# A change to a kernel

A Trainium2 kernel in Tile. Each change is traced through the code before it is run; then its result is given, and at the end why.

## The inputs

From the reference program:

~~~python
D_MODEL = 1024
BATCH = 1
SEQ = 1024
DEPTH = 1
D_S5 = 512
S5_GROUP = 16
S5_GROUPS = D_S5 // S5_GROUP
S5_STATE = 64
D_HY = 512
HY_ORDER = 2
HY_SHORT = 3
HY_BANDS = 16
HY_EMB = 1 + 2 * HY_BANDS
HY_HIDDEN = 64
HY_FAST_DECAY = math.log(1e-2) / 0.3
HY_SLOW_DECAY = math.log(1e-2) / 1.5
N_DIRS = 2
N_BRANCH = 2
D_FF = -(-8 * D_MODEL // (3 * 256)) * 256
D_IN = D_S5 + (HY_ORDER + 1) * D_HY + N_BRANCH * D_MODEL
EPS = 1e-6
kernel_name = "hybrid_s5_hyena_gated_encoder_block"
~~~

The reference program's inputs, by name, type and shape:

~~~text
x: float32 [1, 1024, 1024]
c: float32 [1, 1024]
ada_w: float32 [1, 1024, 6144]
ada_b: float32 [1, 6144]
norm1_g: float32 [1, 1024]
norm2_g: float32 [1, 1024]
w_in: float32 [1, 1024, 4096]
s5_lam_re: float32 [1, 2, 32, 64]
s5_lam_im: float32 [1, 2, 32, 64]
s5_log_step: float32 [1, 2, 32]
s5_b_re: float32 [1, 2, 32, 64, 16]
s5_b_im: float32 [1, 2, 32, 64, 16]
s5_c_re: float32 [1, 2, 32, 16, 64]
s5_c_im: float32 [1, 2, 32, 16, 64]
s5_d: float32 [1, 512]
s5_glu_w: float32 [1, 512, 512]
s5_glu_b: float32 [1, 512]
hy_conv_w: float32 [1, 3, 1536]
hy_conv_b: float32 [1, 1536]
hy_ffn_w1: float32 [1, 33, 64]
hy_ffn_b1: float32 [1, 64]
hy_ffn_w2: float32 [1, 64, 64]
hy_ffn_b2: float32 [1, 64]
hy_ffn_w3: float32 [1, 64, 2048]
hy_ffn_b3: float32 [1, 2048]
hy_freq: float32 [1, 64]
hy_decay: float32 [1, 2048]
hy_bias: float32 [1, 2, 512]
w_branch_a: float32 [1, 512, 1024]
w_branch_b: float32 [1, 512, 1024]
w_out: float32 [1, 1024, 1024]
ffn_w_gu: float32 [1, 1024, 5632]
ffn_w_down: float32 [1, 2816, 1024]
final_g: float32 [1024]
~~~

## The kernel

This version passes the check below. Parts that the changes do not touch are left out, as marked.

~~~python
from contextlib import ExitStack
import numpy as np
import concourse.bass as bass
import concourse.tile as tile
from concourse import mybir
F32 = mybir.dt.float32
F32R = mybir.dt.float32r
I32 = mybir.dt.int32
ACTF = mybir.ActivationFunctionType
ALU = mybir.AluOpType
PSUM = bass.MemoryType.PSUM
DRAM = bass.MemoryType.DRAM
L = 1024
P = 128
MAGIC = 12582912.0
TWO_PI = 6.283185307179586
# ... lines 17 to 91 left out
        tt = (slot + s_).astype(np.float32)
# ... lines 93 to 109 left out
def split(E, src, hi, lo, lo_eng=None):
    E.nc.scalar.copy(hi, src)
    (lo_eng or E.nc.vector).tensor_tensor(out=lo, in0=src, in1=bc(hi), op=ALU.subtract)
def mm3(E, out, lhs, rhs, start, stop, shared=False):
    n = len(lhs)
    for i in range(n):
        (lh, ll), (rh, rl) = lhs[i], rhs[i]
        first, last = start and i == 0, stop and i == n - 1
        E.nc.tensor.matmul(out=out, lhsT=lh, rhs=rh, start=first, stop=False, skip_group_check=shared)
        E.nc.tensor.matmul(out=out, lhsT=lh, rhs=rl, start=False, stop=False, skip_group_check=shared)
        E.nc.tensor.matmul(out=out, lhsT=ll, rhs=rh, start=False, stop=last, skip_group_check=shared)
def rooms(pool, suffix=""):
    at = pool if callable(pool) else lambda tag: pool
    return lambda tag, shape, name=None, dt=F32, bufs=1: \
        at(tag + suffix).tile(shape, dt, tag=tag + suffix, name=name or tag, bufs=bufs)
# ... lines 125 to 161 left out
def emit_filters(E):
    nc, d = E.nc, E.d
    sp = lambda: ps.tile([P, 2, 256], F32, tag="sp", name="sp", bufs=3)
    with ExitStack() as ctx:
        fp = ctx.enter_context(E.tc.tile_pool(name="flt", bufs=1, reuse_waits="tile"))
        ps = ctx.enter_context(E.tc.tile_pool(name="flt_ps", bufs=2, space=PSUM, reuse_waits="tile"))
        for o in range(2):
            for hf in range(2):
                cs = slice(256 * hf, 256 * hf + 256)
# ... lines 171 to 195 left out
                ET = fp.tile([P, 8, 256], F32, tag="E", name="ET")
# ... lines 197 to 234 left out
def fold(E, room, Tc, Ts):
    nc = E.nc
    V, GP = nc.vector, nc.gpsimd
    one = Ts is Tc
    parts = {"even": [], "odd": []}
    if not one:
        for s in parts:
            hl = [room(t, [P, 2, 4, 256], t + s, F32R) for t in ("fh", "fl")]
# ... lines 243 to 258 left out
        GP.tensor_tensor(out=w[:, 2], in0=q[:, 0], in1=q[:, 1], op=ALU.subtract)
        GP.tensor_tensor(out=w[:, 3], in0=q[:, 0], in1=q[:, 1], op=ALU.add)
# ... lines 261 to 265 left out
        GP.tensor_tensor(out=w[:, 2], in0=q[:, 0], in1=q[:, 1], op=ALU.add)
        GP.tensor_tensor(out=w[:, 3], in0=q[:, 0], in1=q[:, 1], op=ALU.subtract)
# ... lines 268 to 297 left out
def transform(E, out, offs, rhs, start, stop, shared=False):
# ... lines 299 to 304 left out
        E.nc.tensor.matmul(out=out, lhsT=c32(E, offs[i]), rhs=rhs[i][0], start=start and i == 0,
                           stop=stop and i == n - 1, skip_group_check=shared)
# ... lines 307 to 327 left out
        pt = sp()
# ... lines 329 to 335 left out
def combine_even(E, room, inv, product):
# ... lines 337 to 350 left out
    G = [room("g", [P, 2, 256], "G", bufs=4) for _ in range(2)]
# ... lines 352 to 368 left out
def combine_odd(E, room, inv, g, ce, so, y):
    V = E.nc.vector
    for i, z in enumerate((so, ce[:, 3::-1])):
        U, W = inv("U"), inv("W")
# ... lines 373 to 376 left out
        for out, own, other, t in ((z[:, 0:2], U, W, T_NTAN), (z[:, 3:1:-1], W, U, T_TAN)):
            V.tensor_tensor(out=out, in0=own, in1=out, op=ALU.add)
            tmp = room("t2", [P, 2, 256], "tw", bufs=2)
# ... lines 380 to 384 left out
    E.nc.gpsimd.tensor_tensor(out=y[:, 7:3:-1], in0=ce, in1=so, op=ALU.subtract)
# ... lines 386 to 402 left out
def long_conv(E, room, inv, sp, T, o, hf, out):
    parts = fold(E, room, T, T)
    yield
    def even(ft):
# ... lines 407 to 422 left out
def hyena_half(E, room, ps, hf):
# ... lines 424 to 426 left out
    sp = lambda name="sp": ps.tile([P, 2, 256], F32, tag=f"sp{hf}", name=name)
    T, x1 = slots("T"), room("x", [P, 8, 256], "x1")
# ... lines 429 to 438 left out
    for th in range(2):
# ... lines 440 to 450 left out
    out, left = {}, dict(enumerate(gens))
# ... lines 452 to 460 left out
def emit_hyena(E, fill):
    nc, d = E.nc, E.d
    with ExitStack() as ctx:
# ... lines 464 to 466 left out
        ps = ctx.enter_context(E.tc.tile_pool(name="hy_ps", bufs=1, space=PSUM, reuse_waits="tile"))
        E.c32 = E.dft.tile([P, A5T_OFF], F32, tag="hi", name="c32")
        E.c32t = E.dft.tile([P, NCONST - A5T_OFF], F32, tag="lo", name="c32t")
# ... lines 470 to 474 left out
        with E.tc.high_priority(E.tc.cur_priority - at):
            for th in range(2):
                for i in range(4):
                    hl = [h0_tile(E, i, k, th) for k in range(2)]
# ... lines 479 to 487 left out
def cmul(E, pool, out, a, b, shape, tag, eng=None, conj=False):
    eng = eng or E.nc.vector
    for k, op in enumerate((ALU.add, ALU.subtract) if conj else (ALU.subtract, ALU.add)):
        t = [pool.tile(shape, F32, tag=f"{tag}{i}", name=f"{tag}{i}") for i in range(2)]
        pairs = ((a[0], b[0]), (a[1], b[1])) if k == 0 else ((a[1], b[0]), (a[0], b[1]))
        for i in range(2):
            eng.tensor_tensor(out=t[i], in0=pairs[i][0], in1=pairs[i][1], op=ALU.mult)
        eng.tensor_tensor(out=out[k], in0=t[0], in1=t[1], op=op)
def s5_params(E, op, sp, ps):
    nc, d = E.nc, E.d
    V = nc.vector
    G = 32
# ... lines 500 to 508 left out
    def tt(a, b, op=ALU.mult, out=None):
# ... lines 510 to 522 left out
    def exp_parts(x):
# ... lines 524 to 530 left out
        tt(q, r2, out=q)
        tt(q, r, ALU.add, out=q)
        ts(k, 127.0, 8388608.0, ALU.add, ALU.mult, out=k)
        ki = sp.tile([P, G], I32, tag="ki", name="ki")
# ... lines 535 to 538 left out
    def load_t(name):
        raw = sp.tile([G, P], F32, tag="raw", name="raw", bufs=2)
        for s in range(2):
            nc.sync.dma_start(out=raw[:, 64 * s:64 * s + 64], in_=d[name][0, s])
        pt = ps.tile([P, G], F32, tag="tt", name="ptr", bufs=2)
        nc.tensor.transpose(pt, raw, E.ident[0:G, 0:G])
        o = new()
        nc.scalar.copy(o, pt)
# ... lines 547 to 549 left out
    for s in range(2):
        nc.sync.dma_start(out=ls[64 * s:64 * s + 64], in_=d["s5_log_step"][0, s:s + 1].to_broadcast([64, G]))
    sc, e = exp_parts(ls)
    step = tt(sc, e)
    tt(step, sc, ALU.add, out=step)
# ... lines 555 to 558 left out
    tt(em1, sc, ALU.add, out=em1)
    th = tt(lim, step)
# ... lines 561 to 565 left out
    h2 = tt(h, h)
    s = horner(h2, SIN_C)
    tt(s, h2, out=s)
    stt(s, 1.0, h, ALU.add, ALU.mult, out=s)
    cc = horner(h2, COS_C)
    tt(cc, h2, out=cc)
# ... lines 572 to 579 left out
    tt(den, t, ALU.add, out=den)
    V.reciprocal(den, den)
    cre, cim = new(), new()
    tt(num, lre, out=cre)
    tt(aim, lim, out=t)
    tt(cre, t, ALU.add, out=cre)
    tt(cre, den, out=cre)
    tt(aim, lre, out=cim)
    tt(num, lim, out=t)
    tt(cim, t, ALU.subtract, out=cim)
    tt(cim, den, out=cim)
    r8 = tt(mag, mag)
    tt(r8, r8, out=r8)
    tt(r8, r8, out=r8)
# ... lines 594 to 597 left out
    wl = ts(th, 1.0 / TWO_PI)
    u8 = (ts(tt(s, s), -2.0, 1.0, ALU.mult, ALU.add), stt(s, 2.0, cc, ALU.mult, ALU.mult))
    for _ in range(3):
        sq = (new(), new())
        cmul(E, sp, sq, u8, u8, [P, G], "u8t")
        u8 = sq
    pw = [sp.tile([P, 9, G], F32, name=f"pw{i}") for i in range(2)]
# ... lines 605 to 608 left out
    for m in (1, 2, 4):
        b = [pw[i][:, m:m + 1].to_broadcast([P, m, G]) for i in range(2)]
        cmul(E, sp, [pw[i][:, m + 1:2 * m + 1] for i in range(2)], [pw[i][:, 1:m + 1] for i in range(2)], b,
             [P, m, G], f"pwt{m}_")
    ec = [op.tile([P, 9, G], F32, name=f"ec{i}") for i in range(2)]
    eb = [op.tile([P, 8, G], F32, name=f"eb{i}") for i in range(2)]
    f, b = slice(0, 64), slice(64, 128)
    ebt = [sp.tile([P, 8, G], F32, name=f"ebt{i}") for i in range(2)]
    for i in range(2):
        nc.scalar.copy(ec[i][f], pw[i][f])
        nc.scalar.copy(ec[i][b, 0], pw[i][b, 0])
        nc.scalar.copy(ec[i][b, 1:9], pw[i][b, 8:0:-1])
        nc.scalar.copy(ebt[i][f], pw[i][f, 7::-1])
        nc.scalar.copy(ebt[i][b], pw[i][b, 0:8])
    cmul(E, sp, eb, ebt, [x.unsqueeze(1).to_broadcast([P, 8, G]) for x in u8], [P, 8, G], "ebm", conj=True)
    keep = op.tile([P, 5, G], F32, name="s5keep")
    for i, a in enumerate((cre, cim, r8, w, wl)):
        nc.gpsimd.tensor_copy(keep[:, i], a)
    return (keep[:, 0], keep[:, 1]), keep[:, 2], keep[:, 3], keep[:, 4], ec, eb
def emit_s5(E, before):
    nc, d = E.nc, E.d
    V, GP = nc.vector, nc.gpsimd
    f, b = slice(0, 64), slice(64, 128)
    with ExitStack() as ctx:
        op = ctx.enter_context(E.tc.tile_pool(name="s5k", bufs=1, reuse_waits="tile"))
        ps = ctx.enter_context(E.tc.tile_pool(name="s5_ps", bufs=1, space=PSUM, reuse_waits="tile"))
        cs = op.tile([P, 8], F32, name="cs2")
        nc.scalar.activation(out=cs, in_=E.pf[:, PF_C:PF_C + 8], func=ACTF.Silu)
        nc.vector.tensor_copy(E.cs, cs)
        j8 = op.tile([P, 1, P], F32, name="j8")
        nc.sync.dma_start(out=j8[:, 0], in_=d["c_j8"])
        with E.tc.tile_pool(name="s5p", bufs=1, reuse_waits="tile") as pp:
            coef, r8, wh, wl, ec, eb = s5_params(E, op, pp, ps)
            before()
        sp = ctx.enter_context(E.tc.tile_pool(name="s5", bufs=1, reuse_waits="tile"))
# ... lines 644 to 648 left out
        V.tensor_copy(diag, E.ident[0:64, 0:16])
        for g in range(1, 4):
            V.tensor_tensor(out=diag, in0=diag, in1=E.ident[0:64, 16 * g:16 * g + 16], op=ALU.add)
        bz = [op.tile([P, 640], F32, name=f"bz{k}") for k in range(2)]
        W = P + 2
        xs = [op.tile([P, 4, W], F32, name=f"xs{k}") for k in range(2)]
        rd = op.tile([P, 4, W], F32, name="rd")
        for t in bz + xs + [rd]:
            GP.memset(t, 0.0)
        T = lambda tag, shape=None, bufs=1: sp.tile(shape or [P, 4, P], F32, tag=tag, name=tag, bufs=bufs)
        beside = E.dft.tile([P, 4, 4, P], F32, tag="ax", name="beside")
        for q in range(8):
            gs = slice(4 * q, 4 * q + 4)
            B4 = lambda ap, n: ap[:, gs].unsqueeze(2).to_broadcast([P, 4, n])
            braw = [T(f"braw{i}", [P, 4, 16], 2) for i in range(2)]
            craw = [T(f"craw{i}", [64, P], 2) for i in range(2)]
            for s in range(2):
                r = slice(64 * s, 64 * s + 64)
                for i, n in enumerate(("re", "im")):
                    nc.sync.dma_start(out=braw[i][r], in_=d["s5_b_" + n][0, s, gs].rearrange("g p c -> p g c"))
                    nc.sync.dma_start(out=craw[i][:, r], in_=d["s5_c_" + n][0, s, gs].rearrange("g c p -> (g c) p"))
            e4 = lambda ap, n, m: ap[:, :, gs].rearrange("p t g -> p g t").unsqueeze(3).to_broadcast([P, 4, n, m])
            b4 = lambda ap, n, m: ap.unsqueeze(2).to_broadcast([P, 4, n, m])
            pt = ps.tile([P, 2, 64], F32, tag="tt", name="tc", bufs=2)
            for i in range(2):
                nc.tensor.transpose(pt[:, i], craw[i], E.ident[0:64, 0:64])
            ct = T("ct", [P, 2, 64])
            nct = T("nct", [P, 2, 64])
            nc.scalar.copy(ct, pt)
            nc.scalar.mul(nct, pt, -1.0)
            cv = lambda ap, i: ap[:, i].rearrange("p (g c) -> p g c", g=4)
            CC = [T(f"cc{i}", [P, 4, 9, 16], 2) for i in range(2)]
            sh = [P, 4, 9, 16]
            for k, (c_, sgn) in enumerate(((ct, ALU.subtract), (nct, ALU.add))):
                tmp = [T(f"rt{i}", sh) for i in range(2)]
                for i in range(2):
                    V.tensor_tensor(out=tmp[i], in0=b4(cv(c_, i), 9, 16), in1=e4(ec[i ^ k], 9, 16), op=ALU.mult)
                V.tensor_tensor(out=CC[k], in0=tmp[0], in1=tmp[1], op=sgn)
            Bb = [T(f"bb{i}", [P, 4, 16], 2) for i in range(2)]
            cmul(E, sp, Bb, braw, [B4(coef[0], 16), B4(coef[1], 16)], [P, 4, 16], "bt", GP)
            Bw = [T(f"bw{i}", [P, 4, 8, 16]) for i in range(2)]
            cmul(E, sp, Bw, [b4(x, 8, 16) for x in Bb], [e4(x, 8, 16) for x in eb], [P, 4, 8, 16], "wt", GP)
            BT = []
            for i in range(2):
                pt = ps.tile([P, 4, P], F32, tag="tt", name="tt", bufs=2)
                for g in range(4):
                    nc.tensor.transpose(pt[:, g], Bw[i][:, g].rearrange("p t c -> p (t c)"), E.ident)
                bt = T(f"BT{i}")
                nc.scalar.copy(bt, pt)
                BT.append(bt)
            for k in range(2):
                for s in range(2):
                    r = slice(64 * s, 64 * s + 64)
                    o = bz[k][r, 64 * s:64 * s + 576].rearrange("p (q x) -> p q x", x=144)[:, :, 0:16]
                    nc.scalar.copy(o, Bb[k][r])
            kp = ps.tile([P, 9, 16], F32, tag="tt", name="kp", bufs=2)
            for g in range(4):
                for k in range(2):
                    nc.tensor.matmul(out=kp, lhsT=bz[k][:, P * g:P * g + P], rhs=CC[k][:, g],
                                     start=(g == 0 and k == 0), stop=(g == 3 and k == 1))
            Kt = T("Kt", [P, 9, 16])
            kb = T("kb", [64, 16])
            nc.scalar.copy(Kt, kp)
            nc.scalar.copy(kb, kp[b, 0])
            V.scalar_tensor_tensor(out=kb, in0=diag, scalar=dcol[:, q:q + 1], in1=kb, op0=ALU.mult, op1=ALU.add)
            V.tensor_tensor(out=Kt[f, 0], in0=kp[f, 0], in1=kb, op=ALU.add)
            line = E.klines[gs].rearrange("g c x -> (g c) x")
            nc.sync.dma_start(out=line[:, 112:240], in_=Kt[f, 0:8].rearrange("p i c -> p (i c)"))
            nc.sync.dma_start(out=line[:, 0:112], in_=Kt[b, 2:9].rearrange("p i c -> p (i c)"))
            D = T("D", bufs=2)
            for t in range(8):
                nc.sync.dma_start(out=D[16 * t:16 * t + 16],
                                  in_=E.klines[gs, :, 16 * (7 - t):16 * (7 - t) + P].rearrange("g c x -> c g x"))
            U = T("U", bufs=2)
            nc.sync.dma_start(out=U, in_=E.uS[gs].rearrange("g t c j -> (t c) g j"))
            J = lambda ap: ap[:, gs].unsqueeze(2).to_broadcast([P, 4, P])
            ph, kk, co, si = T("ph"), T("phk"), T("cos"), T("sin")
            for g in range(4):
                nc.scalar.activation(out=ph[:, g], in_=j8[:, 0], func=ACTF.Copy, scale=col(wh, 4 * q + g))
            V.tensor_scalar(out=kk, in0=ph, scalar1=MAGIC, scalar2=None, op0=ALU.add)
            V.scalar_tensor_tensor(out=ph, in0=kk, scalar=MAGIC, in1=ph, op0=ALU.subtract, op1=ALU.subtract)
            for g in range(4):
                V.scalar_tensor_tensor(out=ph[:, g], in0=j8[:, 0], scalar=col(wl, 4 * q + g), in1=ph[:, g],
                                       op0=ALU.mult, op1=ALU.subtract)
# ... lines 733 to 738 left out
            nc.scalar.copy(rd[:, :, 1:P + 1], J(r8))
            bu = []
            for i in range(2):
                pt = ps.tile([P, 4, P], F32, tag=f"bu{i}", name=f"bu{i}")
                for g in range(4):
                    nc.tensor.matmul(out=pt[:, g], lhsT=BT[i][:, g], rhs=U[:, g], start=True, stop=True)
                bu.append(pt)
            for i, sgn in ((0, ALU.add), (1, ALU.subtract)):
                p = [T(f"rt{k}") for k in range(2)]
                V.tensor_tensor(out=p[0], in0=bu[i], in1=co, op=ALU.mult)
                V.tensor_tensor(out=p[1], in0=bu[1 - i], in1=si, op=ALU.mult)
                V.tensor_tensor(out=xs[i][:, :, 1:P + 1], in0=p[0], in1=p[1], op=sgn)
            S = [T(f"S{i}", [P, 4, W]) for i in range(2)]
            fl = lambda ap: ap.rearrange("p g j -> p (g j)")
            n = 4 * W
            for i in range(2):
                o, r, x = fl(S[i]), fl(rd), fl(xs[i])
# ... lines 756 to 759 left out
            M = [T(f"M{i}") for i in range(2)]
            for i, sgn, eng in ((0, ALU.subtract, V), (1, ALU.add, GP)):
                p = [beside[:, 2 * (q % 2) + k] if i else T(f"rt{k}") for k in range(2)]
# ... lines 763 to 766 left out
            for g in range(4):
                for k in range(2):
                    nc.tensor.matmul(out=yp[:, g], lhsT=CC[k][:, g, 1:9].rearrange("p i c -> p (i c)"), rhs=M[k][:, g],
                                     start=k == 0, stop=False)
                nc.tensor.matmul(out=yp[:, g], lhsT=D[:, g], rhs=U[:, g], start=False, stop=True)
            z = T("z")
            nc.scalar.copy(z, yp)
            nc.sync.dma_start(out=E.zS[q // 2][4 * (q % 2):4 * (q % 2) + 4].rearrange("g t c j -> (t c) g j"), in_=z)
def emit_consts(E, cp):
    nc, d = E.nc, E.d
    E.ident = cp.tile([P, P], F32, name="ident")
    nc.sync.dma_start(out=E.ident, in_=d["c_ident"])
    E.ones = cp.tile([P, P], F32, name="ones")
    nc.vector.memset(E.ones, 1.0)
def emit_dft(E, cp):
    nc, d = E.nc, E.d
    E.tab = cp.tile([P, 64], F32, name="tab")
    nc.sync.dma_start(out=E.tab, in_=d["c_tab"])
    E.dft_hi, E.dft_lo = (E.dft.tile([P, A5T_OFF], F32R, tag=n, name="dft_" + n) for n in ("hi", "lo"))
# ... lines 786 to 789 left out
def load_setup(E, fp):
    nc, d = E.nc, E.d
    first = fp.tile([11, P], F32, name="first")
    rows = E.wp.tile([P, P], F32, tag="wf", name="rows", bufs=2)
    nc.vector.memset(rows, 0.0)
    nc.sync.dma_start(out=first[PF_C:PF_C + 8], in_=d["c"].rearrange("a (r p) -> (a r) p", p=P))
    for off, name in ((PF_FB, "hy_ffn_b1"), (PF_FB + 1, "hy_ffn_b2"), (PF_FR, "hy_freq")):
        nc.sync.dma_start(out=first[off:off + 1].rearrange("a (s c) -> a s c", s=2),
                          in_=d[name].unsqueeze(1).to_broadcast([1, 2, 64]))
# ... lines 799 to 808 left out
    for s in range(2):
        r = slice(64 * s, 64 * s + 64)
        nc.sync.dma_start(out=w2[r, r], in_=d["hy_ffn_w2"][0])
    E.rows, E.mlp_in = (first, rows), (feat, w1, w2)
def emit_setup(E, cp):
    nc = E.nc
    E.pf, E.pk = (cp.tile([P, n], F32, name=f"pk{n}") for n in (11, P))
    for rows, out in zip(E.rows, (E.pf, E.pk)):
        n = rows.shape[0]
        pt = E.mm.tile([P, n], F32, tag="mm", name="pkp")
        nc.tensor.transpose(pt, rows, E.ident[0:n, 0:n])
        nc.vector.tensor_copy(out, pt)
    E.cs = cp.tile([P, 8], F32, name="cs")
    nc.scalar.activation(out=E.cs, in_=E.pf[:, PF_C:PF_C + 8], func=ACTF.Silu)
    E.mod = cp.tile([P, 4, 8], F32, name="mod")
def emit_ada(E, chunks, sums, loads):
    nc = E.nc
    for q in chunks:
        for hf in range(2):
            acc = sums()
            for k in range(8):
# ... lines 830 to 832 left out
                if k == 0:
                    nc.vector.tensor_scalar(out=acc, in0=w, scalar1=col(E.cs, 0), scalar2=None, op0=ALU.mult)
                elif k % 2:
                    nc.scalar.mul(w, w, col(E.cs, k))
                    nc.gpsimd.tensor_tensor(out=acc, in0=acc, in1=w, op=ALU.add)
                else:
                    nc.vector.scalar_tensor_tensor(out=acc, in0=w, scalar=col(E.cs, k), in1=acc,
# ... lines 840 to 849 left out
def emit_ada_end(E, psum, chunks, room):
    nc = E.nc
    for n, q in enumerate(chunks):
        acc = room(n)
        nc.sync.dma_start(out=acc, in_=E.acc[q - 2])
        if q in (2, 5):
            pt = psum.tile([P, L], F32, tag="mm", name="modr")
# ... lines 857 to 860 left out
        else:
            mod_columns(E, q, acc, psum, E.mod[:, q - 1], E.pk[:, PK_N2:PK_N2 + 8] if q == 4 else None)
def mod_columns(E, q, acc, psum, out, gain=None):
    nc = E.nc
    pt = psum.tile([P, 8], F32, tag="mm", name="modp")
# ... lines 866 to 870 left out
def sum_sq(E, x, junk, out):
    E.nc.scalar.activation(out=junk, in_=x, func=ACTF.Square, accum_out=out)
def inv_rms(E, ss, n=1):
# ... lines 874 to 884 left out
    pt = psum.tile([P, 4, P], F32, tag=tag, name="xT")
    for i in range(4):
        E.nc.tensor.matmul(out=pt[:, i], lhsT=xs[i][:, P * k:P * k + P], rhs=dg[:, i], start=True, stop=True)
# ... lines 888 to 891 left out
        E.nc.vector.tensor_scalar(out=dg[:, i], in0=E.ident, scalar1=col(r, i), scalar2=None, op0=ALU.mult)
    return dg
def load_w(E, ap, kt=8, cols=P, tile=None):
    nc = E.nc
    f = E.wp.tile([P, kt, cols], F32, tag="wf", name="wf", bufs=2)
# ... lines 897 to 908 left out
        E.nc.sync.dma_start(out=w, in_=src)
# ... lines 910 to 913 left out
        w = [E.h0.tile([P, 2, 256], F32, tag=f"{'hl'[i % 2]}{i // 2 + 2 * n - 12}", name="aw") for i in range(4)]
    m = 8 // len(w)
    for i, t in enumerate(w):
        E.nc.sync.dma_start(out=t, in_=src[:, m * i:m * i + m])
    return lambda k: w[k // m][:, k % m]
def emit_mod1(E, ap, ps, blocks):
# ... lines 920 to 922 left out
    row = ap.tile([1, L], F32, name="scrow")
# ... lines 924 to 942 left out
    pt = ps.tile([P, 16], F32, tag="mcol", name="mcol")
# ... lines 944 to 958 left out
        E.nc.sync.dma_start(out=x, in_=E.d["x"][0, P * t:P * t + P])
        E.x8.append(x)
def emit_stats1(E, th):
    ss = E.cp.tile([P, 12], F32, name=f"ss1{th}")
    for t in range(4):
        sum_sq(E, E.x8[4 * th + t], E.cv.tile([P, L], F32, tag="cv", name="junk", bufs=3), col(ss, t))
    E.r1.append(inv_rms(E, ss, 4))
def emit_norm1(E):
    nc = E.nc
    for th in range(2):
        xs = E.x8[4 * th:4 * th + 4]
        dg = diagonals(E, E.wp, "wl", E.r1[th])
        for k in range(8):
            pt = normalised_T(E, E.mm, "mm", xs, dg, k)
# ... lines 973 to 978 left out
            if th:
                hl = E.h1.tile([P, 2, 512], F32R, tag=f"k{k}", name=f"hT{k}")
                hi, lo = hl[:, 0], hl[:, 1]
# ... lines 982 to 985 left out
            split(E, h, hi, lo)
def proj(E, c, halves=(0, 1)):
    w = load_w(E, E.d["w_in"][0, :, P * c:P * c + P])
    for th in halves:
        pt = E.mm.tile([P, 512], F32, tag="mm", name="pj")
        dense(E, pt, w, lambda k: E.hT[k, th], 8)
        yield slice(512 * th, 512 * th + 512), pt
    emit_turn(E)
def emit_conv(E, ct):
# ... lines 995 to 999 left out
    for r, pt in proj(E, 4 + ct):
        nc.scalar.copy(u[:, r], pt)
        nc.scalar.activation(out=a[:, r], in_=pt, func=ACTF.Identity, scale=w[1], bias=col(E.pk, PK_CB + ct))
    pt = u
# ... lines 1004 to 1016 left out
    E.turn.append((ct, s))
def emit_turn(E):
    nc = E.nc
    for ct, s in E.turn:
        dst = (E.vT if ct < 4 else E.x1T)[(ct % 4) // 2]
        o = P * (ct % 2)
        for g in (0, 4):
            tp = E.mm.tile([P, 4, P], F32, tag="mm", name="tp")
            for i in range(4):
                nc.tensor.transpose(tp[:, i], s[:, (g + i) // 2, i % 2], E.ident)
            tt = E.cv.tile([P, 4, P], F32, tag="hk", name="tt", bufs=2)
            nc.scalar.copy(tt, tp)
            nc.sync.dma_start(out=dst[:, g:g + 4, o:o + P], in_=tt)
    E.turn = []
def emit_u(E, ct):
    u = E.cv.tile([P, 8, P], F32, tag="cv", name="us", bufs=3)
    for r, pt in proj(E, ct):
        E.nc.scalar.copy(u[:, :, r.start // 8:r.stop // 8], pt.rearrange("p (j t) -> p t j", t=8))
    for g in range(8):
        E.nc.sync.dma_start(out=E.uS[8 * ct + g].rearrange("t c j -> c t j"), in_=u[16 * g:16 * g + 16])
GATES_A = 12
def emit_gates_a(E):
    for c in range(16):
        halves = (0, 1) if c < GATES_A else (1,)
        r0 = slice(512 * halves[0], L)
        g = E.cv.tile([P, L], F32, tag="cv", name="ga", bufs=3)
        for r, pt in proj(E, 16 + c, halves):
            E.nc.scalar.activation(out=g[:, r], in_=pt, func=ACTF.Tanh, scale=0.5)
        E.nc.sync.dma_start(out=E.gates[c, :, r0], in_=g[:, r0])
def emit_gates_b(E, psum):
    nc = E.nc
    for c in range(GATES_A, 16):
        w = load_w(E, E.d["w_in"][0, :, 2048 + P * c:2048 + P * c + P])
        pt = psum.tile([P, 512], F32, tag="mm", name="gp")
# ... lines 1051 to 1054 left out
def emit_glu(E):
    nc, d = E.nc, E.d
    V = nc.vector
    hb = E.cp.tile([P, 4], F32, name="hb")
    V.tensor_scalar(out=hb, in0=E.pk[:, PK_GB:PK_GB + 4], scalar1=0.5, scalar2=None, op0=ALU.mult)
    nat = lambda ap: ap.rearrange("p (j t) -> p t j", t=8)
    with E.tc.tile_pool(name="glu", bufs=1, reuse_waits="tile") as zp:
        zf = []
        zh, zl = ([zp.tile([P, L], F32R, name=f"z{n}{i}") for i in range(4)] for n in "hl")
        for i in range(4):
# ... lines 1065 to 1068 left out
            nc.scalar.copy(nat(zh[i]), f)
            V.tensor_tensor(out=nat(zl[i]), in0=f, in1=nat(bc(zh[i])), op=ALU.subtract)
            zf.append(f)
        for c in range(4):
            w = load_w(E, d["s5_glu_w"][0, :, P * c:P * c + P], 4)
            sg = E.cv.tile([P, L], F32, tag="cv", name="sg", bufs=3)
            for th in range(2):
                r = slice(512 * th, 512 * th + 512)
                pt = E.mm.tile([P, 512], F32, tag="mm", name="gl")
# ... lines 1078 to 1081 left out
            hl = zp.tile([P, 2, L], F32R, tag="za", name="za", bufs=2)
            nc.scalar.mul(hl[:, 0], sg, 0.5)
            V.scalar_tensor_tensor(out=hl[:, 1], in0=sg, scalar=0.5, in1=bc(hl[:, 0]), op0=ALU.mult, op1=ALU.subtract)
            nc.sync.dma_start(out=E.za[c], in_=bc(hl))
def h0_tile(E, n, part, th):
    t = f"{'hl'[part]}{2 * n + th}"
    return E.h0.tile([P, 512], F32R, tag=t, name="z" + t)
def branch(E, out, w, z, th):
    dense(E, out, w, lambda k: (z[k, 0, th], z[k, 1, th]), 4)
def emit_branch_a(E, psum):
# ... lines 1092 to 1098 left out
    for c in range(8):
        w = load_w(E, d["w_branch_a"][0, :, P * c:P * c + P], 4)
        for th in range(2):
            r = slice(512 * th, 512 * th + 512)
            g = E.gp.tile([P, 512], F32, tag="g", name="ga", bufs=4)
            nc.sync.dma_start(out=g, in_=E.gates[c, :, r])
            pt = psum.tile([P, 512], F32, tag="mm", name="br")
            branch(E, pt, w, z, th)
            nc.vector.scalar_tensor_tensor(out=g, in0=g, scalar=1.0, in1=pt, op0=ALU.add, op1=ALU.mult)
            nc.sync.dma_start(out=E.ya[c, :, r], in_=g)
def load_x(E, x1, t):
    with E.tc.issue_after(E.loaded.ins):
        for i in range(4):
            E.nc.sync.dma_start(out=x1[i], in_=E.d["x"][0, P * (t + i):P * (t + i) + P])
def emit_merge(E, psum, x1, between):
    nc, d = E.nc, E.d
    V = nc.vector
    for th in range(2):
        for c in range(8):
            E.mT[c, th] = [E.actT.tile([P, 512], F32R, tag="a", name="mT") for _ in range(2)]
    with E.tc.tile_pool(name="brb", bufs=1, reuse_waits="tile") as zp:
        for c in range(8):
            w = load_w(E, d["w_branch_b"][0, :, P * c:P * c + P], 4)
            for th in range(2):
                r = slice(512 * th, 512 * th + 512)
# ... lines 1124 to 1127 left out
                pt = psum.tile([P, 512], F32, tag="mm", name="br")
# ... lines 1129 to 1131 left out
                split(E, g, *E.mT[c, th])
            between(c)
            if c == 6:
                load_x(E, x1[0:4], 0)
def norm2_rows(E, pool, ps, tag, sq):
    nc = E.nc
    ss = E.cp.tile([P, 12], F32, name="ss2")
    nc.vector.tensor_reduce(out=ss[:, 0:4], in_=sq, op=ALU.add, axis=mybir.AxisListType.X)
    r = inv_rms(E, ss, 4)
    dg = pool("dg", [P, 4, P])
    for i in range(4):
        nc.vector.tensor_scalar(out=dg[:, i], in0=E.ident, scalar1=col(r, i), scalar2=None, op0=ALU.mult)
    pt = ps.tile([P, 512], F32, tag=tag, name="rrow")
    nc.tensor.matmul(out=pt, lhsT=E.ones, rhs=dg.rearrange("p a b -> p (a b)"), start=True, stop=True)
    row = pool("rrow", [P, 512])
    nc.scalar.copy(row, pt)
    return row
def norm2(E, out, xs, k, row, ps, tag):
    nc = E.nc
    pt = ps.tile([P, 4, P], F32, tag=tag, name="xT2")
    for i in range(4):
        nc.tensor.transpose(pt[:, i], xs[i][:, P * k:P * k + P], E.ident)
    pt = pt.rearrange("p a b -> p (a b)")
    scale, shift = (col(E.mod[:, i], k) for i in (3, 2))
    if k % 2:
        nc.scalar.activation(out=out, in_=pt, func=ACTF.Identity, scale=scale)
        nc.gpsimd.tensor_tensor(out=out, in0=out, in1=row, op=ALU.mult)
    else:
        nc.vector.scalar_tensor_tensor(out=out, in0=pt, scalar=scale, in1=row, op0=ALU.mult, op1=ALU.mult)
    nc.scalar.activation(out=out, in_=out, func=ACTF.Identity, bias=shift)
def emit_out(E, psum, x1, even, between):
    nc, d = E.nc, E.d
    V = nc.vector
    with E.tc.tile_pool(name="wo", bufs=1, reuse_waits="tile") as op, \
            E.tc.tile_pool(name="n2", bufs=3, space=PSUM, reuse_waits="tile") as ps:
        for th in range(2):
            xs = x1[4 * th:4 * th + 4]
            sq = E.cp.tile([P, 4, 4], F32, name="sq")
            for q in range(4):
                cs = slice(256 * q, 256 * q + 256)
                wh, wl = ((op if q % 2 else even).tile([P, 8, 256], F32R, tag=t, name=t) for t in ("woh", "wol"))
                for k in range(0, 8, 4):
                    f = E.wp.tile([P, 4, 256], F32, tag="wf", name="wof", bufs=2)
                    E.loaded = nc.sync.dma_start(
                        out=f, in_=d["w_out"][0, P * k:P * k + 4 * P, cs].rearrange("(k p) n -> p k n", p=P))
                    split(E, f, wh[:, k:k + 4], wl[:, k:k + 4])
                for i in range(4):
                    pt = psum.tile([P, 256], F32, tag="mm", name="wop")
                    r = slice(P * i, P * i + P)
                    mm3(E, pt, [(E.mT[k, th][0][:, r], E.mT[k, th][1][:, r]) for k in range(8)],
                        [(wh[:, k], wl[:, k]) for k in range(8)], True, True)
                    tmp = op.tile([P, 256], F32, tag="tmp", name="tmp", bufs=3)
                    x = xs[i][:, cs]
                    V.tensor_tensor(out=tmp, in0=pt, in1=E.g1[:, cs], op=ALU.mult)
                    V.tensor_tensor(out=x, in0=x, in1=tmp, op=ALU.add)
                    sum_sq(E, x, op.tile([P, 256], F32, tag="junk", name="junk2", bufs=2), sq[:, i, q:q + 1])
                if th == 0 and q == 2:
                    load_x(E, x1[4:8], 4)
                if (th, q) == (1, 0):
                    between()
            for i in range(4):
                nc.sync.dma_start(out=E.x1d[4 * th + i], in_=xs[i])
            if th:
                return sq
            row = norm2_rows(E, rooms(op), ps, "n2", sq)
            for k in range(8):
                h = E.actT.tile([P, 512], F32, tag="a", name="h2")
                norm2(E, h, xs, k, row, ps, "n2")
                E.h[k, 0] = h
                hl = [E.actT.tile([P, 512], F32R, tag="a", name="h2T") for _ in range(2)]
                split(E, h, *hl)
                E.B["B11" if k < 4 else "B21"].append(hl)
FF = 22
FH = FF // 2
def strassen_a(TT, a11, a12, a21, a22, s1, s2, s3, s4):
    TT(out=s1, in0=a21, in1=a22, op=ALU.add)
    TT(out=s2, in0=s1, in1=a11, op=ALU.subtract)
    TT(out=s3, in0=a11, in1=a21, op=ALU.subtract)
    TT(out=s4, in0=a12, in1=s2, op=ALU.subtract)
def emit_norm2_end(E, fp, ps, x1, sq, close, more, step):
    nc = E.nc
    V = nc.vector
    room = lambda tag, shape: fp.tile(shape, F32, tag="u", name=tag, bufs=NU)
    TT = lambda out, a, b, op: V.tensor_tensor(out=out, in0=a, in1=b, op=op)
    ss = E.cp.tile([P, 12], F32, name="ss2")
    V.tensor_reduce(out=ss[:, 0:4], in_=sq, op=ALU.add, axis=mybir.AxisListType.X)
    r = inv_rms(E, ss, 4)
    dg = room("dg", [P, 4, P])
    for i in range(4):
        V.tensor_scalar(out=dg[:, i], in0=E.ident, scalar1=col(r, i), scalar2=None, op0=ALU.mult)
    h2 = []
    mine = lambda: E.actT.tile([P, 512], F32R, tag="a", name="h2T")
    tmp = lambda: fp.tile([P, 512], F32, tag="ws", name="Ts", bufs=3)
    def put(n, src, at):
        hl = [at(), at()]
        split(E, src, *hl)
        E.B[n].append(hl)
    for k in range(8):
        pt = normalised_T(E, ps, "b", x1[4:8], dg, k)
        h = room("h2", [P, 512])
        nc.scalar.activation(out=h, in_=pt, func=ACTF.Identity, scale=col(E.mod[:, 3], k), bias=col(E.mod[:, 2], k))
        h2.append(h)
        if k < 4:
            t1 = tmp()
# ... lines 1236 to 1240 left out
    at = [(lambda: pool.tile([P, 512], F32R, tag="a", name="h2T")) if i < 2 else mine for i in range(4)]
    for i in range(4):
        put("B22", h2[i + 4], at[i])
    step(1)
    for i in range(4):
        TT(h2[i], h2[i + 4], h2[i], ALU.subtract)
        TT(E.h[i, 0], h2[i], E.h[i, 0], ALU.add)
        put("T2", E.h[i, 0], at[i])
    step(2)
    for i in range(4):
        put("T3", h2[i], at[i])
    step(3)
    for i in range(4):
        t4 = tmp()
# ... lines 1255 to 1257 left out
def emit_gu(E, fp, ps, begin):
# ... lines 1259 to 1262 left out
    def weights(f, A):
        load = lambda t, c0: nc.sync.dma_start(
            out=t, in_=d["ffn_w_gu"][0, :, c0:c0 + P].rearrange("(k p) n -> p k n", p=P))
        g = E.wp.tile([P, 8, P], F32, tag="wf", name="wg", bufs=2)
        load(g, P * f)
        gh, gl = (E.wp.tile([P, 8, P], F32R, tag=t, name=t, bufs=2) for t in ("wh", "wl"))
        split(E, g, gh, gl, nc.gpsimd)
# ... lines 1270 to 1275 left out
        def put(n, src):
            t = fp.tile([P, 2, 4, P], F32R, tag="op", name="op", bufs=6)
            split(E, src, t[:, 0], t[:, 1])
# ... lines 1279 to 1298 left out
    def gate(A):
        def go(out, a, b, start):
            mm3(E, out, A[a], E.B[b], start, True, True)
        X, Y, Z = bank(), bank(), bank()
        go(X, "A11", "B11", True)
        p1 = u("p1")
        nc.scalar.copy(p1, X)
        yield
        go(X, "A12", "B21", False)
# ... lines 1308 to 1312 left out
        nc.scalar.copy(p5, Z)
# ... lines 1314 to 1334 left out
    def each(gs, n=1):
        for _ in range(n):
            for g in gs:
                next(g)
    for j in range(FH):
        E.act = []
# ... lines 1341 to 1362 left out
    E.nc.sync.dma_start(out=t, in_=E.ad[n][j])
def load_b(E, t, i, h, j):
    r = (FH * (i - 1) + j) * P
    E.nc.sync.dma_start(out=t, in_=E.d["ffn_w_down"][0, r:r + P, 512 * (h - 1):512 * h])
def down_step(E, out, a, b, start, stop, tiles=range(4)):
# ... lines 1368 to 1383 left out
            t = E.wp.tile([P, 2, 512], F32R, tag=("wh", "wl")[n], name="dop", bufs=2) if j < 2 else \
# ... lines 1385 to 1389 left out
def emit_down(E, fp, ps, X):
    nc, d = E.nc, E.d
    V, GP = nc.vector, nc.gpsimd
    TT = V.tensor_tensor
    v = lambda name: fp.tile([P, 512], F32, tag="v", name=name, bufs=24)
    sq = E.cp.tile([P, 8, 2], F32, name="sq3")
# ... lines 1396 to 1410 left out
    def b(n, j):
# ... lines 1412 to 1427 left out
        return operand(t, GP if j % 3 == 2 else V)
    def product(out, na, nb, start, j0=0, groups=(range(4),)):
        ops = []
        for tiles in groups:
            for j in range(j0, FH):
                if len(ops) <= j - j0:
                    ops.append((a(na, j), b(nb, j)))
                down_step(E, out, *ops[j - j0], start and j == 0, j == FH - 1, tiles)
            yield from tiles
    def load_y(t, h):
        y[t, h] = v("y")
        nc.sync.dma_start(out=y[t, h], in_=E.x1d[t, :, 512 * h:512 * h + 512])
        return y[t, h]
    def add(t, h, c, own=None):
        tmp = own if own is not None else v("tmp")
        TT(out=tmp, in0=c, in1=half(g2, h), op=ALU.mult)
        TT(out=y[t, h], in0=y[t, h], in1=tmp, op=ALU.add)
    def done(t, h):
        sum_sq(E, y[t, h], v("junk"), sq[:, t, h:h + 1])
        GP.tensor_tensor(out=y[t, h], in0=y[t, h], in1=half(fg, h), op=ALU.mult)
    def finish(t):
        ss = fp.tile([P, 3], F32, tag="ss", name="ss3", bufs=2)
        TT(out=ss[:, 0:1], in0=sq[:, t, 0:1], in1=sq[:, t, 1:2], op=ALU.add)
# ... lines 1451 to 1455 left out
    for t in product(X, "A11", "B11", True, EARLY):
        p1.append(v("p1"))
        nc.scalar.copy(p1[t], X[t])
    Y = banks(ps)
    g2, fg = (fp.tile([P, L], F32, name=n) for n in ("g2r", "fg"))
    nc.sync.dma_start(out=g2, in_=E.g2d.to_broadcast([P, L]))
    nc.sync.dma_start(out=fg, in_=d["final_g"].rearrange("(a c) -> a c", a=1).to_broadcast([P, L]))
    for t in product(Y, "S2", "T2", True):
        u2.append(v("u2"))
        TT(out=u2[t], in0=Y[t], in1=p1[t], op=ALU.add)
    for t in product(X, "A12", "B21", False):
# ... lines 1467 to 1469 left out
    for t in product(Y, "S3", "T3", False):
        u3.append(v("u3"))
# ... lines 1472 to 1475 left out
    for t in product(X, "S1", "T1", True):
        p5.append(v("p5"))
        nc.scalar.copy(p5[t], X[t])
# ... lines 1479 to 1492 left out
def hybrid_block(tc, d):
    E = Env()
    E.tc, E.nc, E.d = tc, tc.nc, d
    nc = E.nc
    pool = lambda st, name, **kw: st.enter_context(tc.tile_pool(name=name, bufs=kw.pop("bufs", 1), reuse_waits="tile", **kw))
    with ExitStack() as top:
        dp = top.enter_context(tc.tile_pool(name="dram", bufs=1, space=DRAM))
        D = lambda name, shape: dp.tile(shape, F32, name=name)
        E.kspec = D("kspec", [2, 2, 8, P, 3, 256])
        E.vT, E.x1T = D("vT", [2, P, 8, 256]), D("x1T", [2, P, 8, 256])
        E.x2, E.za = D("x2", [4, P, L]), D("za", [4, P, 2, L])
        E.klines, E.uS = D("klines", [32, 16, 240]), D("uS", [32, 8, 16, P])
        E.zS = [D(f"zS{i}", [8, 8, 16, P]) for i in range(4)]
        E.acc = D("acc", [4, P, L])
        E.x1d, E.g2d = D("x1d", [8, P, L]), D("g2d", [1, L])
        E.ad = {n: D("ad" + n, [FH, P, 512]) for n in ("A11", "A12", "A22", "S1", "S2", "S3", "S4")}
        E.h, E.B = {}, {n: [] for n in ("B11", "B21", "B22", "T1", "T2", "T3", "T4")}
        E.ya = D("ya", [8, P, L])
        E.gates = D("gates", [16, P, L])
        E.cp = pool(top, "const")
        ws, right, sx, sm = ExitStack(), ExitStack(), ExitStack(), ExitStack()
        E.wp = pool(ws, "w")
        E.z, E.hT, E.mT, E.turn = {}, {}, {}, []
        wo, s1 = ExitStack(), ExitStack()
        with ExitStack() as s0:
            E.h0 = pool(s0, "h0")
            E.dft = pool(s1, "dft")
            with ExitStack() as s2:
                E.cv = pool(s2, "cv")
                E.mm = pool(s2, "mmB", bufs=3, space=PSUM)
                E.h1 = pool(s2, "h1")
                s3 = ExitStack()
                hhp = pool(s3, "hhp", side="right")
                E.hid, E.hid1 = (hhp.tile([P, 2, L], F32R, name=n) for n in ("hid", "hid1"))
                with ExitStack() as s4:
                    ada1 = pool(s4, "ada1", side="right")
                    mlp = pool(s4, "mlp", side="right")
                    ps = pool(s4, "st_ps", space=PSUM)
                    emit_consts(E, E.cp)
# ... lines 1532 to 1536 left out
                    emit_setup(E, E.cp)
# ... lines 1538 to 1542 left out
                emit_dft(E, E.cp)
# ... lines 1544 to 1552 left out
                emit_glu(E)
            with ExitStack() as s2:
                E.gp = pool(s2, "gp")
                mm = pool(s2, "mmC", bufs=2, space=PSUM)
                emit_hyena(E, lambda: [emit_gates_b(E, mm), emit_branch_a(E, mm)])
            s1.close()
            mm = pool(sm, "mmD", bufs=2, space=PSUM)
            pool(right, "edge", side="right").tile([P, 8], F32, name="edge")
            E.actT = pool(right, "actT", bufs=40, side="right")
            xp = pool(sx, "x1", side="right")
            rows = pool(wo, "rows", side="right")
            E.g1 = rows.tile([P, L], F32, name="g1")
            woA = pool(wo, "woA", side="right")
            room = lambda t: xp.tile([P, L], F32, tag=f"x{t}", name="x1")
            x1 = [room(t) for t in range(4)]
            emit_merge(E, mm, x1, lambda c: c in (2, 4, 6) and
                       emit_ada_end(E, mm, ((2, 4, 3)[c // 2 - 1],), lambda n: room(3 + c // 2)))
        with ExitStack() as s0:
            ada2 = pool(s0, "ada2")
            x1 += [room(t) for t in range(4, 8)]
            def last_gate():
                emit_ada(E, (5,), lambda: ada2.tile([P, 512], F32, tag="acc", name="acc"),
                         lambda: ada2.tile([P, 512], F32, tag="aw", name="aw", bufs=2))
                E.g2 = ada2.tile([P, L], F32, name="g2")
                emit_ada_end(E, mm, (5,), lambda n: ada2.tile([P, L], F32, name="row"))
                nc.sync.dma_start(out=E.g2d, in_=E.g2[0:1])
            sq = emit_out(E, mm, x1, woA, last_gate)
        wo.close()
        sm.close()
        ps = pool(top, "ff", bufs=8, space=PSUM)
        with ExitStack() as s0:
            fp = pool(s0, "ffn")
            emit_gu(E, fp, ps, lambda step: emit_norm2_end(
                E, fp, ps, x1, sq, sx.close, lambda: pool(right, "T2", bufs=16, side="right"), step))
            X = emit_down_begin(E, fp, ps)
        ws.close()
        right.close()
        emit_down(E, pool(top, "down"), ps, X)
_INS = ["x", "c", "ada_w", "ada_b", "norm1_g", "norm2_g", "w_in", "s5_lam_re", "s5_lam_im", "s5_log_step", "s5_b_re",
        "s5_b_im", "s5_c_re", "s5_c_im", "s5_d", "s5_glu_w", "s5_glu_b", "hy_conv_w", "hy_conv_b", "hy_ffn_w1",
        "hy_ffn_b1", "hy_ffn_w2", "hy_ffn_b2", "hy_ffn_w3", "hy_ffn_b3", "hy_freq", "hy_decay", "hy_bias",
        "w_branch_a", "w_branch_b", "w_out", "ffn_w_gu", "ffn_w_down", "final_g"]
_OUTS = [((1, 1024, 1024), "float32")]
def kernel(**inputs):
    import numpy as _np
    import concourse.bacc as _bacc
    import concourse.tile as _tile
    from concourse import mybir as _mybir
    from concourse.bass_utils import run_bass_kernel_spmd as _run
    nc = _bacc.Bacc("TRN2", target_bir_lowering=False, num_devices=1)
    arrays, args = {}, {}
    for name, a in [(n, inputs[n]) for n in _INS] + list(make_constants().items()):
        a = _np.ascontiguousarray(a)
        arrays[f"in_{name}_dram"] = a
        args[name] = nc.dram_tensor(f"in_{name}_dram", a.shape, _mybir.dt.from_np(a.dtype), kind="ExternalInput").ap()
    for i, (shape, dtype) in enumerate(_OUTS):
        dt = _mybir.dt.from_np(_np.dtype(dtype))
        args["out"] = nc.dram_tensor(f"out_{i}_dram", shape, dt, kind="ExternalOutput").ap()
    with _tile.TileContext(nc, schedule_with_timeline_sim=True) as tc:
        hybrid_block(tc, args)
    r = _run(nc, [arrays], core_ids=[0])
    got = tuple(r.results[0][f"out_{i}_dram"] for i in range(len(_OUTS)))
    return got[0]
~~~

## The check

Each version is built for the chip and then run in the instruction-level simulator with its race detector on. The run must end, and the outputs must be finite and agree with the reference within bounds. A version can fail by a data race, a semaphore race, a deadlock, NaN or inf, wrong values, a read of memory that it has not written, or a refusal by the build. The simulator fills memory that was never written with NaN and refuses most reads of bytes that still belong to an earlier tile. Tile gives a tile its slot at its first write; tiles of one tag take their slots in the order in which the code first writes them, while other ready work may be reordered; a deadlock over slots is found when the kernel is built. The race detector takes semaphore waits and drains, with what follows from them, as order. Queue order serves between TensorE's matmuls and transposes, except in the row-tile case below; on another engine it does not order a compute instruction's write after an earlier compute instruction's read, whatever the distance. It also counts as data races, when nothing orders them, two engines on one PSUM bank and 32-partition quadrant, reads included; two matmuls from different row tiles of one tiling mode into one bank and quadrant; and two Pool instructions in which different Q7 cores both read or both write the same 16 partitions, the cores being counted from each operand's start partition. A wait on an engine's compute instruction covers its earlier compute instructions. Most reads of SBUF or PSUM bytes last written under another tensor's name are refused, padding included.

## Change 1, to the kernel above

~~~diff
--- before.py
+++ after.py
@@ -1109,7 +1109,7 @@
 def load_x(E, x1, t):
     with E.tc.issue_after(E.loaded.ins):
         for i in range(4):
-            E.nc.sync.dma_start(out=x1[i], in_=E.d["x"][0, P * (t + i):P * (t + i) + P])
+            E.loaded_x = E.nc.sync.dma_start(out=x1[i], in_=E.d["x"][0, P * (t + i):P * (t + i) + P])
 def emit_merge(E, psum, x1, between):
     nc, d = E.nc, E.d
     V = nc.vector
@@ -1159,48 +1159,52 @@
     else:
         nc.vector.scalar_tensor_tensor(out=out, in0=pt, scalar=scale, in1=row, op0=ALU.mult, op1=ALU.mult)
     nc.scalar.activation(out=out, in_=out, func=ACTF.Identity, bias=shift)
-def emit_out(E, psum, x1, even, between):
+def emit_out(E, psum, x1, between):
     nc, d = E.nc, E.d
     V = nc.vector
     with E.tc.tile_pool(name="wo", bufs=1, reuse_waits="tile") as op, \
             E.tc.tile_pool(name="n2", bufs=3, space=PSUM, reuse_waits="tile") as ps:
-        for th in range(2):
-            xs = x1[4 * th:4 * th + 4]
-            sq = E.cp.tile([P, 4, 4], F32, name="sq")
-            for q in range(4):
-                cs = slice(256 * q, 256 * q + 256)
-                wh, wl = ((op if q % 2 else even).tile([P, 8, 256], F32R, tag=t, name=t) for t in ("woh", "wol"))
-                for k in range(0, 8, 4):
-                    f = E.wp.tile([P, 4, 256], F32, tag="wf", name="wof", bufs=2)
+        sq = [E.cp.tile([P, 4, 2], F32, name="sq") for _ in range(2)]
+        for q in range(2):
+            cs = slice(512 * q, 512 * q + 512)
+            w = []
+            for k in range(0, 8, 2):
+                f = E.wp.tile([P, 2, 512], F32, tag="wf", name="wof", bufs=2)
+                with E.tc.issue_after(E.loaded_x.ins):
                     E.loaded = nc.sync.dma_start(
-                        out=f, in_=d["w_out"][0, P * k:P * k + 4 * P, cs].rearrange("(k p) n -> p k n", p=P))
-                    split(E, f, wh[:, k:k + 4], wl[:, k:k + 4])
+                        out=f, in_=d["w_out"][0, P * k:P * k + 2 * P, cs].rearrange("(k p) n -> p k n", p=P))
+                for i in range(2):
+                    t = op.tile([P, 2, 512], F32R, tag="wo", name="wo", bufs=11)
+                    split(E, f[:, i], t[:, 0], t[:, 1])
+                    w.append((t[:, 0], t[:, 1]))
+            for th in range(2):
+                xs = x1[4 * th:4 * th + 4]
                 for i in range(4):
-                    pt = psum.tile([P, 256], F32, tag="mm", name="wop")
+                    pt = psum.tile([P, 512], F32, tag="mm", name="wop")
                     r = slice(P * i, P * i + P)
-                    mm3(E, pt, [(E.mT[k, th][0][:, r], E.mT[k, th][1][:, r]) for k in range(8)],
-                        [(wh[:, k], wl[:, k]) for k in range(8)], True, True)
-                    tmp = op.tile([P, 256], F32, tag="tmp", name="tmp", bufs=3)
+                    mm3(E, pt, [(E.mT[k, th][0][:, r], E.mT[k, th][1][:, r]) for k in range(8)], w, True, True)
+                    tmp = op.tile([P, 512], F32, tag="tmp", name="tmp", bufs=2)
                     x = xs[i][:, cs]
                     V.tensor_tensor(out=tmp, in0=pt, in1=E.g1[:, cs], op=ALU.mult)
                     V.tensor_tensor(out=x, in0=x, in1=tmp, op=ALU.add)
-                    sum_sq(E, x, op.tile([P, 256], F32, tag="junk", name="junk2", bufs=2), sq[:, i, q:q + 1])
-                if th == 0 and q == 2:
+                    sum_sq(E, x, tmp, sq[th][:, i, q:q + 1])
+                if (q, th) == (0, 0):
                     load_x(E, x1[4:8], 4)
-                if (th, q) == (1, 0):
+                if (q, th) == (0, 1):
                     between()
-            for i in range(4):
-                nc.sync.dma_start(out=E.x1d[4 * th + i], in_=xs[i])
-            if th:
-                return sq
-            row = norm2_rows(E, rooms(op), ps, "n2", sq)
-            for k in range(8):
-                h = E.actT.tile([P, 512], F32, tag="a", name="h2")
-                norm2(E, h, xs, k, row, ps, "n2")
-                E.h[k, 0] = h
-                hl = [E.actT.tile([P, 512], F32R, tag="a", name="h2T") for _ in range(2)]
-                split(E, h, *hl)
-                E.B["B11" if k < 4 else "B21"].append(hl)
+                if q:
+                    for i in range(4):
+                        nc.sync.dma_start(out=E.x1d[4 * th + i], in_=xs[i])
+                if (q, th) == (1, 0):
+                    row = norm2_rows(E, rooms(op), ps, "n2", sq[0])
+                    for k in range(8):
+                        h = E.actT.tile([P, 512], F32, tag="a", name="h2")
+                        norm2(E, h, xs, k, row, ps, "n2")
+                        E.h[k, 0] = h
+                        hl = [E.actT.tile([P, 512], F32R, tag="a", name="h2T") for _ in range(2)]
+                        split(E, h, *hl)
+                        E.B["B11" if k < 4 else "B21"].append(hl)
+    return sq[1]
 FF = 22
 FH = FF // 2
 def strassen_a(TT, a11, a12, a21, a22, s1, s2, s3, s4):
@@ -1562,7 +1566,6 @@
             xp = pool(sx, "x1", side="right")
             rows = pool(wo, "rows", side="right")
             E.g1 = rows.tile([P, L], F32, name="g1")
-            woA = pool(wo, "woA", side="right")
             room = lambda t: xp.tile([P, L], F32, tag=f"x{t}", name="x1")
             x1 = [room(t) for t in range(4)]
             emit_merge(E, mm, x1, lambda c: c in (2, 4, 6) and
@@ -1576,7 +1579,7 @@
                 E.g2 = ada2.tile([P, L], F32, name="g2")
                 emit_ada_end(E, mm, (5,), lambda n: ada2.tile([P, L], F32, name="row"))
                 nc.sync.dma_start(out=E.g2d, in_=E.g2[0:1])
-            sq = emit_out(E, mm, x1, woA, last_gate)
+            sq = emit_out(E, mm, x1, last_gate)
         wo.close()
         sm.close()
         ps = pool(top, "ff", bufs=8, space=PSUM)
~~~

### Trace

1. The diff in order.
   - `load_x` now records `E.loaded_x`, its last x DMA.
   - `emit_out` loses `even`. Its loops turn from th/q (q of 4, 256 columns) to q/th (q of 2, 512 columns).
   - `sq` becomes a list of two `[P, 4, 2]` tiles from `E.cp`.
   - Weights become eight `wo` tiles `[P, 2, 512]` per q, `bufs=11`. Their loads sit under `issue_after(E.loaded_x.ins)`.
   - PSUM `wop` grows to `[P, 512]`. `tmp` becomes `[P, 512]` with `bufs=2` and replaces `junk`.
   - The x1d stores run at q=1 and norm2 for th 0 at (1,0). The return is `sq[1]`.
   - Pool `woA` and its argument go.

2. `E.loaded_x`: is it set before use? `emit_merge` calls `load_x(E, x1[0:4], 0)` at c == 6, which precedes `emit_out`. The q=0 weight loads follow x rows 0-3, and the q=1 loads follow rows 4-7, issued after (0,0). Rows 4-7 use tags x4 to x7. Of these x4, x5 and x6 served `emit_ada_end` as `room(3 + c // 2)` for c = 2, 4, 6, all before `emit_out`. No weight load precedes itself in that chain, so it closes.

3. Weights. Trip k=0 loads f `[P, 2, 512]`, 4 KiB in `wf`, with i=0,1 giving k-tiles 0 and 1. Trip k=6 gives 6 and 7. The rearrange makes row block k+i land in `f[:, i]`, so `w[k]` pairs with `E.mT[k, th]`. `split` writes hi by ScalarE and lo by VectorE in SBUF, both legal. `wo` slots: q=0 takes 8 and q=1 takes 3 at once. The other 5 wait for the (0,1) matmuls, which do not need them. No cycle arises from this tag alone.

4. PSUM. `wop` of `[P, 512]` F32 is 2 KiB, exactly one bank. The group in `mm3` starts once at k=0 and ends on the last matmul. Tag `mm` already holds `[P, L]` tiles of 4 KiB, so two slots take 4 banks and `n2` at most 3. The bank count fits in 8.

5. actT at (1,0). mT takes 32 of 40 slots. norm2 needs 8 times three tiles, 24. Free slots are 8, and th=0's mT adds 16 after its (1,0) matmuls: 8 + 16 = 24. This demand is met without th=1's tiles, so norm2 need not wait for (1,1).

6. `sum_sq(E, x, tmp, ...)`: ScalarE writes its Square over `tmp` after VectorE has read `tmp` into x. Tile tracks both accesses to the tile, so that write-after-read is ordered. Each `tmp` stays held until its `sum_sq` has run. That holding matters in step 9.

7. Space at `emit_out`, in bytes:
   - actT 40 x 2048 = 81920; x1 8 x 4096 = 32768; g1 4096.
   - ada2: acc 2048, aw 4096, g2 4096, row 4096 = 14336.
   - wo: 45056 + 4096 + dg 2048 + rrow 2048 = 53248.
   - w: wf 8192, wh 8192, wl 8192 = 24576.

   These make 210944. Printed const tiles (ident, ones, pk128 at 512 each, tab 256, and small ones) add about 2.2 KiB, and edge 32. The sum is near 213200 against the 212992 that the Trainium skill's SBUF page calls approximately 208 KiB usable (224 less 16 of scratch). The excess is about 0.2 KiB, and that page gives the limit only as approximate. Some const tiles may also lie in lines left out. A refusal is possible, but these lines do not settle it.

8. `sq = [E.cp.tile([P, 4, 2], F32, name="sq") for _ in range(2)]`: do the two tiles have two slots? `E.cp = pool(top, "const")` has bufs 1. No tag is given, so the tag is the default. The code's habit shows that it follows the name. `D = lambda name, shape: dp.tile(shape, F32, name=name)` makes all the DRAM tiles from one source line with bufs 1, and they live together. The generator for `E.hid, E.hid1` makes both tiles from one source line with bufs 1, and they live together. Coexisting tiles elsewhere are named apart, such as `f"xs{k}"` and `f"ss1{th}"`. Both new tiles bear "sq", so they share one tag with one slot.

   The old code also had two tiles named "sq". There, th=0's tile was finished in `norm2_rows` before th=1's first write, so one slot sufficed. That lifetime now has to be run by hand:
   - (0,0): four `sum_sq` write `sq[0][:, i, 0:1]`, and `sq[0]` takes the slot.
   - (0,1): i=0 writes `sq[1][:, 0, 0:1]`, its first write. It needs the slot, which `sq[0]` frees only after its last accessor.
   - (1,0): four more writes go to `sq[0][:, i, 1:2]`, then `norm2_rows(..., sq[0])` reads it. That reduce is the last accessor.

9. Could the (1,0) work be moved ahead of the (0,1) write, as other ready work may be? `tmp` has 2 slots, and first writes of one tag keep code order. At (0,1), i=0 and i=1 take both slots, and their `sum_sq` calls wait for the `sq` slot, so neither `tmp` is released. The i=2 `tmp` cannot start, and the four of (1,0) come behind it. Hence `sq[0][:, i, 1:2]` is never written, `norm2_rows` never reads, and `sq[0]` is never released. The cycle is: `sq[1]` first write, `sq[0]` release, (1,0) `tmp`, (0,1) `tmp` release, `sq[1]` first write. No reordering opens it.

10. Remaining places. `between()` at (0,1) writes g2d through ada2 and mm, and adds no release of `sq[0]`. The x1d stores at q=1 read both finished column halves. `return sq[1]` feeds a reduce over `sq`'s last axis, which is 2 wide and consistent with q.

11. Weighing. The slot cycle follows from printed lines on every schedule, and a deadlock over slots is found at the build. The space sum is the rival, over an approximate limit by a few hundred bytes and unsettled. The forecast is a deadlock on the single `sq` slot, with a refusal for space as the lesser possibility.

Verdict before the run: it deadlocks (chance of passing: 6 in 100).

### Result

The version was refused by the build.

~~~text
ValueError: Not enough space for pool "wo" with 52 kb per partition, max_allocated=0 in MemoryType.SB. There was 51.53125 kb per partition left
  Pool allocated at kernel.py:1165
  line 1615, in kernel: hybrid_block(tc, args)
  line 1502, in hybrid_block: with ExitStack() as top:
~~~

## Trying a fix

Step 7 tallied it: pool `wo` asks 53248 bytes, the message's 52 kb, while 51.53125 kb, or 52768 bytes, is left, 480 short. One `wo` slot of 4096 bytes covers that; eight serve each q. Steps 8 and 9 found the hidden shared `sq` slot, which needs two names.

~~~diff
--- before.py
+++ after.py
@@ -1165,5 +1165,5 @@
     with E.tc.tile_pool(name="wo", bufs=1, reuse_waits="tile") as op, \
             E.tc.tile_pool(name="n2", bufs=3, space=PSUM, reuse_waits="tile") as ps:
-        sq = [E.cp.tile([P, 4, 2], F32, name="sq") for _ in range(2)]
+        sq = [E.cp.tile([P, 4, 2], F32, name=f"sqn{th}") for th in range(2)]
         for q in range(2):
             cs = slice(512 * q, 512 * q + 512)
@@ -1175,5 +1175,5 @@
                         out=f, in_=d["w_out"][0, P * k:P * k + 2 * P, cs].rearrange("(k p) n -> p k n", p=P))
                 for i in range(2):
-                    t = op.tile([P, 2, 512], F32R, tag="wo", name="wo", bufs=11)
+                    t = op.tile([P, 2, 512], F32R, tag="wo", name="wo", bufs=10)
                     split(E, f[:, i], t[:, 0], t[:, 1])
                     w.append((t[:, 0], t[:, 1]))
~~~

With ten slots pool `wo` asks 49152 bytes. The second `sq` name costs 32 bytes, leaving 52736, so about 3.5 KB remains. For q=1 two weight tiles go ahead and six wait for the (0,1) matmuls, which need none of them. `sq[1]` no longer waits for `norm2_rows`. Two slots of `tmp` are released by each `sum_sq`. A fault in the new load order or in left-out lines remains the smaller risk. Chance of passing: 87 in 100.

The patched version passed the check.

The pass confirms that ten `wo` slots fit and that the build finds no slot deadlock; the patched version was not run on a chip. The patch cures the space fault. It gives up one weight tile of lead: two q=1 tiles, not three, can precede the release of q=0 tiles. No run tested the `sqn` names alone, so the deadlock they guard against stays reasoned, not shown. Each `sum_sq` releases one slot of `tmp`, not two.

## Why change 1 failed

The rule is that the pools live together must fit in a partition, and the build refuses the pool that does not.

Before the change, `op` held `woh` and `wol` at 8192 bytes each, `tmp` 3072, `junk` 2048, `dg` and `rrow`: 25 KiB. `woA` held another 16 KiB, making 41. Dropping `woA` frees 16 KiB while `wo` grows by 27, so demand rises by 11 KiB. That smaller demand protected these lines.

On a chip. The build refuses this version, so no program exists and nothing reaches a chip.

The trace in hindsight. Step 11 went wrong in ranking. Step 7 had the right `wo` total, 53248, and a total over the limit, but called the excess unsettled because the page says "≈208 KiB". The same page gives 224 active less 16 of scratch, which is 212992.

Step 7 also rounded where a byte count was due. The printed const tiles with 32-byte padding are `ident`, `ones` and `pk128` at 512 each, `tab` 256, `mod` 128, and `pk11`, `cs`, two `ss1`, `ss2`, `sq`, `hb` and `sq3` together 416. That is 2336, plus `edge` 32. Added to 210944, it gives 213312, 320 over. The message's shortfall is 160 more, which the printed lines do not place.

The slot cycle of steps 8 and 9 was never reached: the build stopped at the pool. It remains likely if both "sq" tiles share one slot. The patched version names them apart, and so does not have it on either reading.

To carry over. When a change enlarges a pool, add every pool live at that point in bytes, constants with their padding included, and expect a refusal when the total is above 224 less 16 KiB.
